# A change to a kernel

A Trainium2 kernel in Tile. Each change is traced through the code before it is run; then its result is given, and at the end why.

## The inputs

From the reference program:

~~~python
D_MODEL = 1024
BATCH = 1
SEQ = 1024
DEPTH = 1
DEC_BATCH = 8
DEC_SEQ = 1
PAST_LEN = 8192
PAGE_SIZE = 128
D_CONV = D_MODEL
CONV_A_WIDTH = 31
D_SSM = D_MODEL
SSM_HEAD_DIM = 64
SSM_HEADS = D_SSM // SSM_HEAD_DIM
SSM_GROUPS = 2
D_STATE = 128
SSM_CONV_WIDTH = 4
SSM_CHUNK = 128
D_XBC = D_SSM + 2 * SSM_GROUPS * D_STATE
D_MIX = D_CONV + D_SSM
D_IN = 2 * D_CONV + D_SSM + D_XBC + SSM_HEADS
D_FF = 2816
FFN_RES_WEIGHT = 0.5
NORM_EPS = 1e-5
kernel_name = "hybrid_conformerconv_ssd_macaron_step"
_first_inputs = setup_inputs
_narrow_inputs = setup_inputs
~~~

The reference program's inputs, by name, type and shape:

~~~text
x_prompt: float32 [1, 1024, 1024]
x_sample: float32 [8, 1, 1024]
state_conv_a: float32 [1, 8, 30, 1024]
state_conv_b: float32 [1, 8, 3, 1536]
state_ssm: float32 [1, 8, 16, 64, 128]
ffn1_norm: float32 [1, 1024]
ffn1_w_gate: float32 [1, 1024, 2816]
ffn1_w_up: float32 [1, 1024, 2816]
ffn1_w_down: float32 [1, 2816, 1024]
mix_norm: float32 [1, 1024]
w_in: float32 [1, 1024, 4624]
conv_dw_w: float32 [1, 31, 1024]
conv_dw_b: float32 [1, 1024]
conv_ln_g: float32 [1, 1024]
conv_ln_b: float32 [1, 1024]
ssm_conv_w: float32 [1, 4, 1536]
ssm_conv_b: float32 [1, 1536]
ssm_dt_bias: float32 [1, 16]
ssm_a_log: float32 [1, 16]
ssm_d: float32 [1, 16]
ssm_norm: float32 [1, 1024]
w_out: float32 [1, 2048, 1024]
ffn2_norm: float32 [1, 1024]
ffn2_w_gate: float32 [1, 1024, 2816]
ffn2_w_up: float32 [1, 1024, 2816]
ffn2_w_down: float32 [1, 2816, 1024]
final_norm: float32 [1024]
~~~

## The kernel

This version passes the check below. Parts that the changes do not touch are left out, as marked.

~~~python
import numpy as np
import concourse.bass as bass
import concourse.tile as tile
from concourse import mybir
F32 = mybir.dt.float32
F32R = mybir.dt.float32r
I32 = mybir.dt.int32
AF = mybir.ActivationFunctionType
ALU = mybir.AluOpType
P = 128
D_ = 1024
KT = 8
FF = 2816
NFT = FF // P
# ... lines 15 to 17 left out
WA = 31
WB = 4
EPS = 1e-5
NPR = 512
# ... lines 22 to 28 stand in the diff
_o = 0
for _n, _w in (
    ("ffn1_norm", 8), ("mix_norm", 8), ("ffn2_norm", 8), ("final_norm", 8),
    ("dw_w", 8 * WA), ("dw_b", 8), ("ln_g", 8), ("ln_b", 8),
    ("sc_w", 12 * WB), ("sc_b", 12), ("ssm_norm", 8), ("dskip", 8),
    ("dt_bias", 16), ("a_log", 16),
):
    _V[_n] = (_o, _w)
    _o += _w
# ... lines 38 to 43 stand in the diff
    n = 1
    for d in x.shape[1:]:
        n *= d
    return n
# ... lines 48 to 53 stand in the diff
        t, e = self.ready[name]
        return t + (eng.own if e is eng else LATENCY)
# ... lines 56 to 69 stand in the diff
    def note(self, eng, reads, write, cost):
        self.settle(reads, write)
        s = max(eng.t, self.used.get(write, 0.0), self.at(write, eng))
        for r in reads:
            s = max(s, self.at(r, eng))
        e = s + cost
        eng.t = eng.free(s, e)
        self.ready[write] = (e, eng)
        for r in reads:
            self.used[r] = max(self.used.get(r, 0.0), e)
    def can(self, eng, names, now, tol, but=None):
        if eng.t > now + eng.ahead:
            return False
        lim = max(eng.t, now) + tol if eng.ahead else now - MARGIN
        for q in self.late:
            if q is but:
                break
            if q[2] in names:
                return False
        return all(self.at(n, eng) <= lim for n in names)
    def pump(self, now):
        again = True
        while again:
            again = False
# ... lines 94 to 100 stand in the diff
    def __init__(self, clk, eng, cost, own, ahead):
        self.clk, self.eng, self.cost, self.own, self.ahead, self.t = clk, eng, cost, own, ahead, 0.0
    def free(self, s, e):
        return e
    def __getattr__(self, op):
        f = getattr(self.eng, op)
        def call(*a, **k):
            aps = [x for x in (*a, *k.values()) if hasattr(x, "shape")]
            out = k["out"] if "out" in k else a[0]
            self.clk.note(self, [named(x) for x in aps if x is not out], named(out), self.cost(op, aps, k))
            return f(*a, **k)
        return call
class Queue(Eng):
    line = 0.0
    def free(self, s, e):
        return s + 0.5
def cost_v(op, aps, k):
    return 0.07 + (0.0062 if op == "reciprocal" else 0.00104) * max(size(x) for x in aps) + 0.06 * any(hasattr(k.get(q), "shape") for q in ("scalar", "scalar1"))
class CostS:
    def __init__(self):
        self.table = None
    def __call__(self, op, aps, k):
        c = 0.095 + 0.00083 * size(k["out"]) + 0.0935 * sum(hasattr(k.get(q), "shape") for q in ("scale", "bias"))
# ... lines 124 to 138 left out
def body(tc, xt0, xt1, vec, tri, eye, hexp, wgu1, wgu2,
# ... lines 140 to 142 left out
    PS = bass.MemoryType.PSUM
    cons = tc.alloc_tile_pool(name="cons", bufs=1)
    wp = tc.alloc_tile_pool(name="wp", bufs=3)
# ... lines 146 to 148 left out
    pm = tc.alloc_tile_pool(name="pm", bufs=4, space=PS)
    px = tc.alloc_tile_pool(name="px", bufs=4, space=PS)
    dr = tc.alloc_tile_pool(name="dr", bufs=1, space=bass.MemoryType.DRAM)
    clk = Clock()
    V = Eng(clk, nc.vector, cost_v, 0.12, AHEAD_V)
    S = Eng(clk, nc.scalar, CostS(), 0.05, AHEAD_S)
    T = Eng(clk, nc.tensor, cost_t, 0.0, 0.0)
    D = Queue(clk, nc.sync, cost_d, 0.0, 0.0)
    A = Queue(clk, nc.scalar, cost_d, 0.0, 0.0)
    G = nc.gpsimd
    uid = [0]
    def store(out, in_):
        clk.defer(D, [in_], out, lambda: D.dma_start(out=out, in_=in_))
    def need(eng, *tiles, banks=0):
        return eng, [named(t) for t in tiles], banks
    def slot(n=SLOT, dt=F32, nm="s"):
        uid[0] += 1
        t = sp.tile([P, SLOT], dt, tag="slot", name=f"{nm}{uid[0]}")
        return t[:, :n]
    def tiny(n, nm="t", dt=F32, bufs=None):
        uid[0] += 1
        return tp.tile([P, n], dt, tag=f"tiny{nm}", name=f"{nm}{uid[0]}", bufs=bufs)
    banks = [[0.0, None] for _ in range(4)]
    def aux():
        uid[0] += 1
        t = px.tile([P, 512], F32, tag="aux", name=f"aux{uid[0]}")
        min((q for q in banks if q[1] is None), key=lambda q: q[0])[1] = t
        return t
    def drop(t):
        q = next(q for q in banks if q[1] is t)
        q[0], q[1] = clk.used.get(named(t), 0.0), None
# ... lines 180 to 197 stand in the diff
    def fmm(out, lhsT, rhs):
        T.matmul(out, lhsT, rhs, start=True, stop=True)
    def tr(out, in_, idn):
        T.transpose(out, in_, idn)
    vc = cons.tile([P, NV], F32, name="vc")
    D.dma_start(out=vc[:, :32], in_=vec[:, :32])
    def vv(nm, i=0, w=1):
        o = _V[nm][0] + i
        return vc[:, o:o + w]
# ... lines 207 to 215 left out
    def constants():
        D.dma_start(out=triu, in_=tri)
        D.dma_start(out=wdt_raw, in_=wdt)
        D.dma_start(out=sext[:, :WB - 1], in_=scb)
        yield need(S, wdt_raw)
        w3 = wdt_raw.rearrange("p (k m) -> p k m", k=KT)
        S.activation(out=wdt_hl[:, :, 0], in_=w3, func=AF.Copy)
        yield need(V, wdt_hl)
        V.tensor_tensor(out=wdt_hl[:, :, 1], in0=w3, in1=wdt_hl[:, :, 0].bitcast(F32), op=ALU.subtract)
        yield need(S, vc)
        S.activation(out=aneg, in_=vv("a_log", 0, 16), func=AF.Exp)
        yield need(V, aneg)
        V.tensor_scalar(out=aneg, in0=aneg, scalar1=-1.0, scalar2=None, op0=ALU.mult)
    uctx = cons.tile([P, KT, WA - 1], F32, name="uctx")
    xctx = cons.tile([P, 12, WB - 1], F32, name="xctx")
    hst = [cons.tile([P, 512], F32, name=f"hst{g}") for g in range(2)]
    xsp = [dr.tile([KT, P, NTOK[h]], F32, name=f"xsp{h}") for h in range(2)]
# ... lines 233 to 257 stand in the diff
        for k in range(nk):
            ah, al = acts[k]
            wh = hi[:, k * m:k * m + m]
            wl = lo[:, k * m:k * m + m]
            for j, (ww, aa) in enumerate(((wh, ah), (wh, al), (wl, ah))):
                for q, (c, n) in zip(ps, blocks or BLOCKS[h]):
                    T.matmul(q[:m, :n], ww, aa[:, c:c + n], start=k == 0 and j == 0, stop=k == nk - 1 and j == 2)
            if k % CHUNK == CHUNK - 1:
                run.step()
    def rsqrt_small(v, n):
# ... lines 268 to 270 left out
        V.tensor_scalar(out=t, in0=v.bitcast(I32), scalar1=1, scalar2=None, op0=ALU.logical_shift_right)
        V.tensor_scalar(out=y.bitcast(I32), in0=t, scalar1=-1, scalar2=0x5F3759DF, op0=ALU.mult, op1=ALU.add)
        for _ in range(3):
            V.scalar_tensor_tensor(out=a, in0=y, scalar=-0.5, in1=y, op0=ALU.mult, op1=ALU.mult)
            V.tensor_tensor(out=a, in0=a, in1=v, op=ALU.mult)
            V.scalar_tensor_tensor(out=y, in0=a, scalar=1.5, in1=y, op0=ALU.add, op1=ALU.mult)
        return y
    def rstd_stat(acc, n, dim):
        nch = -(-n // P)
        ps = aux()
# ... lines 281 to 284 left out
        V.tensor_scalar(out=v, in0=ps[:, :nch], scalar1=1.0 / dim, scalar2=EPS, op0=ALU.mult, op1=ALU.add)
        drop(ps)
        return rsqrt_small(v, nch)
    def spread(y, n):
        pb = [aux()]
# ... lines 290 to 295 left out
    def gather(pb, n, out, scale=1.0):
# ... lines 297 to 300 left out
    def rstd_task(acc, n, dim, out):
        yield need(T, acc, banks=1)
        y = rstd_stat(acc, n, dim)
        yield need(T, y, banks=1 + (n > NPR))
        pb = spread(y, n)
        yield need(S, *pb)
        gather(pb, n, out)
    def add_sq(acc, t, first):
# ... lines 309 to 312 left out
        S.activation(out=q, in_=t, func=AF.Square)
        clk.defer(V, [q], acc, lambda: V.tensor_tensor(out=acc, in0=acc, in1=q, op=ALU.add))
    def rms_task(st, h, gname, spill=None):
        n = NTOK[h]
        rs = slot(n, nm="rs")
        yield from rstd_task(st.acc, n, D_, rs)
        hn = []
        last = None
        for k in range(KT + 1):
            if k < KT:
                yield need(V, st.x[k], rs)
                t = slot(n, nm="hn")
                V.scalar_tensor_tensor(out=t, in0=st.x[k][:, :n], scalar=vv(gname, k), in1=rs, op0=ALU.mult, op1=ALU.mult)
                if spill:
                    store(spill[k], st.x[k][:, :n])
                st.x[k] = None
            if last is not None:
                yield need(S, last)
# ... lines 331 to 336 stand in the diff
        while len(st.x) < min(d + 2, KT):
            t = slot(NTOK[h], nm="x")
            D.dma_start(out=t, in_=src[len(st.x)])
# ... lines 340 to 350 stand in the diff
        def gate(f):
# ... lines 352 to 358 stand in the diff
            if late_norm:
                for q, o, r in each(ps, h, t, st.rs):
                    V.tensor_tensor(out=o, in0=q, in1=r, op=ALU.mult)
                S.activation(out=t, in_=t, func=AF.Silu)
            else:
                for q, o in each(ps, h, t):
                    S.activation(out=o, in_=q, func=AF.Silu)
            return ps
        def up(f):
            def go(w):
                cur["u"] = mmt(h)
                mm3(cur["u"], w, st.hn, h, KT)
            def post():
                t = cur.pop(("t", f))
                for q, o in each(cur.pop("u"), h, t):
                    V.tensor_tensor(out=o, in0=o, in1=q, op=ALU.mult)
                if late_norm:
                    V.tensor_tensor(out=t, in0=t, in1=st.rs, op=ALU.mult)
                hs[f] = split(t, h)
# ... lines 378 to 394 stand in the diff
                    add_sq(st.acc, st.x[d], d == 0)
# ... lines 396 to 402 stand in the diff
            c, m = ((0, TAIL), (TAIL, n - TAIL))[b]
            def go(w):
                if b == 0:
                    kept[d] = w
                cur["d"] = [mmt(1)[0]]
                mm3(cur["d"], kept[d], [hs[f0 + i] for i in range(nf)], h, nf, blocks=((c, m),))
            def post():
                o = st.x[d][:, c:c + m]
                V.scalar_tensor_tensor(out=o, in0=cur["d"][0][:, :m], scalar=0.5, in1=o, op0=ALU.mult, op1=ALU.add)
                if d == 0:
                    st.acc = slot(m, nm="acc")
# ... lines 414 to 422 stand in the diff
                out += [gate(done), up(done)]
                done += 1
            if last and gi == len(groups) - 1:
                out += [end(d, b) for b in range(2) for d in range(KT)]
            else:
                out += [down(gi, d) for d in range(KT)]
        return out
    def win_units(h, st, mx):
        def ready():
            return st.hn is not None
        n = NTOK[h]
        cur = {}
        def mmul(m, post):
# ... lines 436 to 442 stand in the diff
                for q, o in each(cur.pop(KT + i), h, sg):
                    S.activation(out=o, in_=q, func=AF.Sigmoid)
            def post_a():
                sg = cur["sg"]
# ... lines 447 to 449 left out
                else:
                    S.activation(out=u[:, :WA - 1], in_=uctx[:, i, :], func=AF.Copy)
                for q, o, r in each(cur.pop(i), h, u[:, WA - 1:], sg):
                    V.tensor_tensor(out=o, in0=r, in1=q, op=ALU.mult)
                if h == 0:
                    S.activation(out=uctx[:, i, :], in_=u[:, NPR:NPR + WA - 1], func=AF.Copy)
                else:
                    store(ca_p[i], u[:, NPR:NPR + WA - 1])
                mx.u.append(u)
            return [mmul(KT + i, post_b), mmul(i, post_a)]
        def dtu():
            def go(w):
                ps = cur["dt"] = mmt(h)
                for k, (ah, al) in enumerate(st.hn):
                    both = wdt_hl[:, k].rearrange("p j m -> p (j m)")
                    for j, (ww, aa) in enumerate(((both, ah), (both[:, :HEADS], al))):
                        for q, (c, w) in zip(ps, BLOCKS[h]):
                            T.matmul(q[:ww.shape[-1], :w], ww, aa[:, c:c + w], start=k == 0 and j == 0,
                                     stop=k == KT - 1 and j == 1)
                    run.step()
            def post():
# ... lines 471 to 477 stand in the diff
                r = slot(SLOT, nm="xr")
                if h == 0:
                    G.memset(r[:, :WB - 1], 0.0)
                else:
                    S.activation(out=r[:, :WB - 1], in_=xctx[:, i, :], func=AF.Copy)
                for q, o in each(ps, h, r[:, WB - 1:]):
                    S.activation(out=o, in_=q, func=AF.Copy)
                if h == 0:
                    S.activation(out=xctx[:, i, :], in_=r[:, NPR:NPR + WB - 1], func=AF.Copy)
                    S.activation(out=sext[:, WB - 1, i, :], in_=r[:, NPR + WB - 1:NPR + WB - 1 + NS], func=AF.Copy)
                else:
                    store(cb_p[i], r[:, NPR:NPR + WB - 1])
                run.add([taps(i, r)], True)
            return mmul(24 + i, post)
        def taps(i, r):
            yield need(S, r)
            y = slot(n, nm="xc")
            S.activation(out=y[:, :NPR], in_=r[:, :NPR], func=AF.Identity, scale=vv("sc_w", i * WB), bias=vv("sc_b", i))
            if h == 0:
                pr = tiny(NS * WB, "cs").rearrange("p (k b) -> p k b", b=NS)
                yield need(V, sext)
                V.tensor_tensor(out=pr, in0=sext[:, :, i], op=ALU.mult,
                                in1=vv("sc_w", i * WB, WB)[:, :, None].to_broadcast([P, WB, NS]))
# ... lines 501 to 504 left out
            for k in range(1, WB):
                yield need(V, y)
                V.scalar_tensor_tensor(out=y[:, :NPR], in0=r[:, k:k + NPR], scalar=vv("sc_w", i * WB + k),
                                       in1=y[:, :NPR], op0=ALU.mult, op1=ALU.add)
            del r
            yield need(S, y)
            S.activation(out=y, in_=y, func=AF.Silu)
# ... lines 512 to 515 left out
        def zu(i):
            def post():
                z = slot(n, nm="z")
                for q, o in each(cur.pop(16 + i), h, z):
                    S.activation(out=o, in_=q, func=AF.Silu)
                store(zsp[h][i], z)
                mx.z += 1
                if i == KT - 1:
                    st.hn = None
            return mmul(16 + i, post)
        out = []
        for i in range(KT):
            out += glu(i)
        out.append(dtu())
# ... lines 530 to 538 stand in the diff
                if j == 0:
                    reload(st, h, xsp[h], d)
                cur["p"] = mmt(h)
                mm3(cur["p"], w, mx.ysh if j else mx.yah, h, KT)
            def post():
                for q, o in each(cur["p"], h, st.x[d]):
                    V.tensor_tensor(out=o, in0=q, in1=o, op=ALU.add)
                if j:
# ... lines 547 to 562 stand in the diff
        nch = NCH + (h == 0)
        w = nch * HEADS
        yield need(T, mx.dtT, banks=1)
        ps = aux()
# ... lines 567 to 576 left out
        V.tensor_tensor(out=c3(x), in0=p4[:, :, 0], op=ALU.add,
                        in1=vv("dt_bias", 0, 16)[:, None, :].to_broadcast([P, nch, HEADS]))
        yield need(V, x)
        V.tensor_tensor(out=c3(x), in0=c3(x), in1=p4[:, :, 1], op=ALU.add)
        drop(ps)
        yield need(V, x)
        e = tl("de")
        V.scalar_tensor_tensor(out=e, in0=x, scalar=-1.0, in1=x, op0=ALU.mult, op1=ALU.max)
        yield need(S, e)
        S.activation(out=e, in_=e, func=AF.Exp, scale=-1.0)
        yield need(V, e)
        q = tl("dq")
        V.tensor_scalar(out=q, in0=e, scalar1=2.0, scalar2=None, op0=ALU.add)
# ... lines 590 to 592 left out
        V.tensor_tensor(out=e, in0=e, in1=q, op=ALU.mult)
        yield need(V, e)
        V.tensor_tensor(out=q, in0=e, in1=e, op=ALU.mult)
        yield need(V, q)
        p = tl("dp")
        V.tensor_scalar(out=p, in0=q, scalar1=1.0 / 17, scalar2=None, op0=ALU.mult)
# ... lines 599 to 601 left out
        V.tensor_scalar(out=x, in0=x, scalar1=0.0, scalar2=None, op0=ALU.max)
        V.scalar_tensor_tensor(out=p, in0=p, scalar=1.0, in1=e, op0=ALU.add, op1=ALU.mult)
        yield need(V, p)
        mx.dt = tl("dt")
        V.scalar_tensor_tensor(out=mx.dt, in0=p, scalar=2.0, in1=x, op0=ALU.mult, op1=ALU.add)
        yield need(V, mx.dt)
        mx.a = tl("da")
        V.tensor_tensor(out=c3(mx.a), in0=c3(mx.dt), op=ALU.mult,
                        in1=aneg[:, None, :].to_broadcast([P, nch, HEADS]))
        mx.dtT = None
        W = NCH * HEADS
        yield need(T, mx.a, banks=1)
# ... lines 614 to 618 left out
        S.activation(out=acsT[:W], in_=ps[:W, :P], func=AF.Copy)
        store(acsd[h].rearrange("c h t -> (c h) t"), acsT[:W])
        mx.cd = tiny(W, "cd", bufs=1)
        S.activation(out=mx.cd, in_=ps[:, P:P + W], func=AF.Copy)
        drop(ps)
        yield need(T, acsT, banks=1)
# ... lines 625 to 627 left out
        mx.acs = tiny(W, "acs", bufs=1)
        S.activation(out=mx.acs, in_=ps[:, :W], func=AF.Copy)
        drop(ps)
        yield need(V, mx.acs)
        mx.dte = tiny(W, "dte", bufs=1)
        V.tensor_tensor(out=mx.dte, in0=mx.cd, in1=mx.acs, op=ALU.subtract)
        yield need(S, mx.dte)
        S.activation(out=mx.dte, in_=mx.dte, func=AF.Exp)
        S.activation(out=mx.cd, in_=mx.cd, func=AF.Exp)
    def ssd_steps(h, mx):
        def loads(k):
# ... lines 639 to 645 left out
            if h or c:
                ee = rp.tile([P, 4, P], F32, tag="ee", name=f"ee{h}{k}")
                for j in range(2):
                    src = acsd[h][c, g * 8:g * 8 + 8].rearrange("(t j) i -> j t i", j=2)[j]
                    D.dma_start(out=ee[j * HD:(j + 1) * HD], in_=src[None].to_broadcast([HD, 4, P]))
            return ab, ee
        def chunk(k, ab, ee):
# ... lines 653 to 709 left out
            src = yp
# ... lines 711 to 721 left out
            else:
                yield need(V, yo, ee)
                src = slot(512, nm="t1")
# ... lines 725 to 746 left out
    def sample_steps(mx):
        n = NTOK[0]
        o = NCH * HEADS
        yield need(T, mx.dt, mx.a, banks=1)
        ps = aux()
        for j, src in enumerate((mx.dt, mx.a)):
# ... lines 753 to 764 left out
        pb = aux()
# ... lines 766 to 769 left out
        S.activation(out=bc[:NS], in_=pb[:NS], func=AF.Copy)
# ... lines 771 to 780 left out
        S.activation(out=da.rearrange("p (t b) -> p t b", t=KT), in_=ps3[:, :, 1], func=AF.Exp)
# ... lines 782 to 789 left out
        todo = [(g, bh, t) for g in range(2) for bh in range(2) for t in range(g * 4, g * 4 + 4)]
# ... lines 791 to 833 left out
        mx.ya = []
# ... lines 835 to 887 left out
        mx.sum = acc
    def ln_steps(h, mx):
# ... lines 890 to 892 left out
        mx.sum = None
        yield need(T, acc, banks=1 + (h == 0))
        mu = slot(n, nm="mu")
        pb = [aux()]
# ... lines 897 to 912 left out
        rs = slot(n, nm="rs")
# ... lines 914 to 921 left out
    def gate_steps(h, mx):
# ... lines 923 to 941 left out
        for g in range(2):
            rs = slot(n, nm="rs")
# ... lines 944 to 948 left out
    def mix_tasks(h, mx, other):
# ... lines 950 to 960 left out
        def gate():
            yield lambda: mx.ssd_done and (h == 1 or mx.sample_done)
            del mx.xs[KT:]
            yield from gate_steps(h, mx)
            mx.gate_done = True
            yield lambda: other.ffns > h and mx.ya_ready
            mx.ysh = []
            for i in range(KT):
                yield need(S, mx.xs[i])
                mx.ysh.append(split(mx.xs[i], h))
                mx.xs[i] = None
            mx.ys_ready = True
# ... lines 973 to 983 left out
    def final_task(st, acc, yt, c, n, direct=False):
        yield need(T, acc, banks=1)
        y = rstd_stat(acc, n, D_)
        yield need(T, y, banks=1 + (n > NPR))
        pb = spread(y, n)
        rs = pb[0][:, :min(n, NPR)]
        if not direct:
            rs = slot(n, nm="rs")
# ... lines 992 to 1001 left out
    class Runner:
        def __init__(self):
            self.tasks = []
            self.first = []
        def add(self, gens, urgent=False):
            (self.first if urgent else self.tasks).extend([None, g] for g in gens)
        def one(self, tol):
            for tasks in (self.first, self.tasks):
                for tk in tasks:
                    q = tk[0]
                    if callable(q) and not q():
                        continue
                    if isinstance(q, tuple) and not (clk.can(q[0], q[1], T.t, tol) and spare(q[2], T.t)):
                        continue
# ... lines 1016 to 1021 left out
        def step(self):
            clk.pump(T.t)
            while self.one(0.0) or self.one(TOL):
                clk.pump(T.t)
        def until(self, ready):
            tries = 0
            while not ready():
                self.step()
# ... lines 1030 to 1070 stand in the diff
        m.dt_done = m.ssd_done = m.sample_done = m.gate_done = m.ya_ready = m.ys_ready = False
    run = Runner()
    def act(fn):
        return ("act", fn)
# ... lines 1075 to 1086 stand in the diff
        sb.x = []
        for k in range(KT):
            t = slot(NTOK[1], nm="x")
            D.dma_start(out=t, in_=xt1[k])
            sb.x.append(t)
    def first_norm_b():
        load_b()
        def go():
            sb.acc = slot(NTOK[1], nm="acc")
            for k in range(KT):
                yield need(S, sb.x[k])
                add_sq(sb.acc, sb.x[k], k == 0)
            yield from rms_task(sb, 1, "ffn1_norm")
        run.add([go()])
    prog = f1a[:6] + [act(first_norm_b)] + f1a[6:] + [start_norm(sa, 0, "mix_norm")] + f1b[:LEAD]
    prog += [act(lambda: run.add(mix_tasks(0, mx[0], sb)))] + win_units(0, sa, mx[0])
# ... lines 1103 to 1112 stand in the diff
        sa.rs = slot(n, nm="rs")
        sa.late = True
        raw = wp.tile([P, 1024], F32, tag="raw", name="wr0", bufs=RAWS)
# ... lines 1116 to 1130 stand in the diff
            sa.hn.append(split_scaled(sa.x[k], 0, vv("ffn1_norm", k)))
            if k < 2:
                c = slice(k * 512, (k + 1) * 512)
                S.activation(out=hi[:, c], in_=raw[:, c], func=AF.Copy)
                V.tensor_tensor(out=lo[:, c], in0=raw[:, c], in1=hi[:, c].bitcast(F32), op=ALU.subtract)
            if k > 1:
                clk.settle([named(sa.acc)], None)
                add_sq(sa.acc, sa.x[k - 2], k == 2)
        ws = {0: (hi, lo), 1: parts(1, raws.pop(1))}
        for k in (KT - 2, KT - 1):
            add_sq(sa.acc, sa.x[k], False)
        clk.settle([named(ws[1][1])], None)
        clk.settle([named(sa.acc)], None)
        def first_norm():
            yield from rstd_task(sa.acc, n, D_, sa.rs)
# ... lines 1146 to 1184 stand in the diff
SAMPLE_LATE = True
CHUNK = 1
AHEAD_V = 1.3
AHEAD_S = 1.3
# ... lines 1189 to 1191 left out
def prep(inputs):
# ... lines 1193 to 1196 left out
    def tT(a):
        return np.ascontiguousarray(a.T.reshape(-1, P, a.shape[0]))
# ... lines 1199 to 1201 left out
    def cols(v):
        return v.reshape(-1, P).T
    parts = [cols(g[n]) for n in ("ffn1_norm", "mix_norm", "ffn2_norm", "final_norm")]
    parts.append(g["conv_dw_w"].T.reshape(KT, P, WA).transpose(1, 0, 2).reshape(P, -1))
    parts += [cols(g[n]) for n in ("conv_dw_b", "conv_ln_g", "conv_ln_b")]
    parts.append(g["ssm_conv_w"].T.reshape(12, P, WB).transpose(1, 0, 2).reshape(P, -1))
    parts += [cols(g["ssm_conv_b"]), cols(g["ssm_norm"]), cols(np.repeat(g["ssm_d"], HD))]
# ... lines 1209 to 1216 left out
    for i in (1, 2):
        gt = ktile(g[f"ffn{i}_w_gate"])
        up = ktile(g[f"ffn{i}_w_up"])
        d[f"wgu{i}"] = np.ascontiguousarray(np.stack([gt, up], 2))
        d[f"wd{i}"] = ktile(g[f"ffn{i}_w_down"])
    d["win"] = ktile(g["w_in"][:, :36 * P])
    wdt = g["w_in"][:, 36 * P:]
    d["wdt"] = np.ascontiguousarray(wdt.reshape(KT, P, HEADS).transpose(1, 0, 2).reshape(P, -1))
    d["wout"] = ktile(g["w_out"]).reshape(KT, P, 2, 1024)
# ... lines 1226 to 1229 left out
OUTS = {
    "yt0": (KT, P, NTOK[0]), "yt1": (KT, P, NTOK[1]),
# ... lines 1232 to 1234 left out
def post(r):
    y0 = r["yt0"].reshape(D_, -1).T
    y1 = r["yt1"].reshape(D_, -1).T
    c = np.ascontiguousarray
    return (
        c(np.concatenate([y0[:NPR], y1], 0)[None]),
        c(y0[NPR:][:, None, :]),
        c(r["ca_p"].reshape(D_, WA - 1).T[None, None]),
        c(r["cb_p"].reshape(-1, WB - 1).T[None, None]),
        c(r["st_p"].T.reshape(HEADS, HD, P)[None, None]),
        c(r["ca_s"].reshape(D_, WA - 1, NS).transpose(2, 1, 0)[None]),
        c(r["cb_s"].transpose(3, 1, 2, 0).reshape(NS, WB - 1, -1)[None]),
        c(r["st_s"].transpose(2, 1, 0, 3).reshape(NS, HEADS, HD, P)[None]),
    )
# ... lines 1249 to 1255 stand in the diff
        args[k] = nc.dram_tensor(k, a.shape, mybir.dt.from_np(a.dtype), kind="ExternalInput").ap()
    for k, s in OUTS.items():
        args[k] = nc.dram_tensor(k, s, F32, kind="ExternalOutput").ap()
    with tile.TileContext(nc) as tc:
        body(tc, **args)
    r = _run(nc, [arrays], core_ids=[0])
    return post({k: np.array(r.results[0][k]) for k in OUTS})
~~~

## The check

Each version is built for the chip and then run in the instruction-level simulator with its race detector on. The run must end, and the outputs must be finite and agree with the reference within bounds. A version can fail by a data race, a semaphore race, a deadlock, NaN or inf, wrong values, a read of memory that it has not written, or a refusal by the build. The simulator fills memory that was never written with NaN and refuses most reads of bytes that still belong to an earlier tile. Tile gives a tile its slot at its first write; tiles of one tag take their slots in the order in which the code first writes them, while other ready work may be reordered; a deadlock over slots is found when the kernel is built.

## Change 1, to the kernel above

~~~diff
--- before.py
+++ after.py
@@ -22,7 +22,7 @@
 NTOK = (NPR + NS, NPR)
 BLOCKS = (((0, 260), (260, 260)), ((0, 512),))
 GROUPS = (6, 5, 5, 6)
-GROUPS_LAST = (6, 6, 6, 4)
+GROUPS7 = (3, 4, 4, 4, 3, 4)
 SLOT = 552
 NCH = 4
 _V = {}
@@ -38,6 +38,11 @@
 NV = _o
 class State:
     pass
+class Unit:
+    def __init__(self, src, cols, go, post, ready, own=False, fill=None, free=None):
+        self.src, self.cols, self.go, self.post, self.ready = src, cols, go, post, ready
+        self.own, self.fill, self.free = own, fill, free
+        self.rings = 1 if fill else 2 * (src is not None and not own)
 def named(x):
     return (getattr(x, "tensor", None) or x).name
 def size(x):
@@ -48,6 +53,7 @@
 class Clock:
     def __init__(self):
         self.ready, self.used, self.late = {}, {}, []
+        self.count, self.turn = 0, None
     def at(self, name, eng):
         if name not in self.ready:
             return 0.0
@@ -56,14 +62,18 @@
     def reuse(self, new, old):
         self.used[named(new)] = max(self.used.get(named(old), 0.0), self.ready.get(named(old), (0.0,))[0])
     def defer(self, eng, reads, write, fn):
-        self.late.append((eng, [named(r) for r in reads], named(write), fn))
+        self.late.append((eng, [named(r) for r in reads], named(write), fn, self.count))
+        self.count += 1
+    def emit(self, q):
+        was, self.turn = self.turn, q[4]
+        q[3]()
+        self.turn = was
     def settle(self, reads, write):
         i = 0
         while i < len(self.late):
-            eng, r, w, fn = self.late[i]
-            if w in reads or w == write or write in r:
-                self.late.pop(i)
-                fn()
+            _, r, w, _, at = self.late[i]
+            if (w in reads or w == write or write in r) and (self.turn is None or at < self.turn):
+                self.emit(self.late.pop(i))
                 i = 0
             else:
                 i += 1
@@ -94,7 +104,7 @@
             for q in self.late:
                 if self.can(q[0], q[1] + [q[2]], now, 0.0, q):
                     self.late.remove(q)
-                    q[3]()
+                    self.emit(q)
                     again = True
                     break
 class Eng:
@@ -180,18 +190,15 @@
     def spare(n, now):
         return sum(q[1] is None and q[0] <= now for q in banks) >= n
     mms = []
+    def bank():
+        uid[0] += 1
+        t = pm.tile([P, 512], F32, tag="mm", name=f"mm{uid[0]}")
+        if len(mms) >= 4:
+            clk.reuse(t, mms.pop(0))
+        mms.append(t)
+        return t
     def mmt(h, side=False):
-        uid[0] += 1
-        if side:
-            return [aux() for _ in BLOCKS[h]]
-        out = []
-        for b in range(len(BLOCKS[h])):
-            t = pm.tile([P, 512], F32, tag="mm", name=f"mm{uid[0]}_{b}")
-            if len(mms) >= 4:
-                clk.reuse(t, mms.pop(0))
-            mms.append(t)
-            out.append(t)
-        return out
+        return [aux() if side else bank() for _ in BLOCKS[h]]
     def each(ps, h, *tiles):
         for q, (c, n) in zip(ps, BLOCKS[h]):
             yield (q[:, :n], *(t[:, c:c + n] for t in tiles))
@@ -233,25 +240,19 @@
     zsp = [dr.tile([KT, P, NTOK[h]], F32, name=f"zsp{h}") for h in range(2)]
     acsd = [dr.tile([NCH, HEADS, P], F32, name=f"acsd{h}") for h in range(2)]
     bcd = dr.tile([4, NS, P], F32, name="bcd")
-    def split(t, h):
-        n = NTOK[h]
+    def split(t, h, n=None):
+        n = n or NTOK[h]
         hi = slot(n, F32R, "hi")
         lo = slot(n, F32R, "lo")
         S.activation(out=hi, in_=t[:, :n], func=AF.Copy)
         clk.defer(V, [t, hi], lo, lambda: V.tensor_tensor(out=lo, in0=t[:, :n], in1=hi.bitcast(F32), op=ALU.subtract))
         return hi, lo
-    def split_scaled(t, h, scale, late=False):
+    def split_scaled(t, h, scale):
         n = NTOK[h]
         hi = slot(n, F32R, "hi")
         lo = slot(n, F32R, "lo")
         S.activation(out=hi, in_=t[:, :n], func=AF.Copy, scale=scale)
-        def rest():
-            V.scalar_tensor_tensor(out=lo, in0=t[:, :n], scalar=scale, in1=hi.bitcast(F32), op0=ALU.mult,
-                                   op1=ALU.subtract)
-        if late:
-            clk.defer(V, [t, hi], lo, rest)
-        else:
-            rest()
+        V.scalar_tensor_tensor(out=lo, in0=t[:, :n], scalar=scale, in1=hi.bitcast(F32), op0=ALU.mult, op1=ALU.subtract)
         return hi, lo
     def mm3(ps, w, acts, h, nk, m=P, blocks=None):
         hi, lo = w
@@ -331,6 +332,35 @@
                 hn.append(split(last, h))
             last = t
         st.hn = hn
+    def norm7(st, h, gname, rs, whole):
+        n = NTOK[h]
+        m = n // 2
+        st.hn7, tt = [None] * KT, []
+        for k in range(KT // 2):
+            ts = []
+            for j in (k, k + KT // 2):
+                yield need(V, st.x[j], rs)
+                t = slot(n, nm="hn")
+                V.scalar_tensor_tensor(out=t, in0=st.x[j][:, :n], scalar=vv(gname, j), in1=rs, op0=ALU.mult, op1=ALU.mult)
+                yield need(S, t)
+                st.hn7[j] = split(t, h, n if whole or j > k else m)
+                ts.append(t)
+            up, dn = ts
+            a, b = slot(n, nm="t12"), slot(n, nm="t34")
+            yield need(V, up, dn)
+            V.tensor_tensor(out=a[:, :m], in0=up[:, m:], in1=up[:, :m], op=ALU.subtract)
+            V.tensor_tensor(out=b[:, :m], in0=dn[:, m:], in1=up[:, m:], op=ALU.subtract)
+            yield need(V, a)
+            V.tensor_tensor(out=a[:, m:], in0=dn[:, m:], in1=a[:, :m], op=ALU.subtract)
+            yield need(V, a)
+            V.tensor_tensor(out=b[:, m:], in0=dn[:, :m], in1=a[:, m:], op=ALU.subtract)
+            both = []
+            for t in (a, b):
+                yield need(S, t)
+                both.append(split(t, h))
+            tt.append(both)
+            del ts, up, dn, a, b, t
+        st.tt = tt
     def reload(st, h, src, d):
         if d == 0:
             st.x = []
@@ -340,11 +370,11 @@
             st.x.append(t)
     def always():
         return True
-    def ffn_units(h, st, wgu, wd, late_norm=False, rows=None, last=None):
-        groups = GROUPS_LAST if last else GROUPS
+    def ffn_units(h, st, wgu, wd, late_norm=False, rows=None, last=None, plain=None):
+        groups = GROUPS if plain is None else GROUPS7
         starts = [sum(groups[:g]) for g in range(len(groups))]
         def ready():
-            return st.hn is not None and st.normed
+            return st.hn is not None
         n = NTOK[h]
         hs = {}
         cur = {}
@@ -352,7 +382,7 @@
             def go(w, side=False):
                 cur["g", f] = mmt(h, side)
                 mm3(cur["g", f], w, st.hn, h, KT)
-            return (wgu[f][:, 0, :], 1024, go, lambda: post_gate(f), ready)
+            return Unit(wgu[f][:, 0, :], 1024, go, lambda: post_gate(f), ready)
         def post_gate(f):
             t = cur["t", f] = slot(n, nm="sg")
             ps = cur.pop(("g", f))
@@ -378,17 +408,21 @@
                 if f == NFT - 1:
                     st.hn = None
                     st.ffns += 1
-            return (wgu[f][:, 1, :], 1024, go, post, ready)
+            return Unit(wgu[f][:, 1, :], 1024, go, post, ready)
         def down(gi, d):
             f0, nf = starts[gi], groups[gi]
             def go(w):
                 if rows is not None and gi == 0:
                     reload(st, h, rows, d)
-                cur["d"] = mmt(h)
+                side = cur["side"] = plain is not None and h == 0 and spare(2, T.t)
+                cur["d"] = mmt(h, side)
                 mm3(cur["d"], w, [hs[f0 + i] for i in range(nf)], h, nf)
             def post():
                 for q, o in each(cur["d"], h, st.x[d]):
                     V.scalar_tensor_tensor(out=o, in0=q, scalar=0.5, in1=o, op0=ALU.mult, op1=ALU.add)
+                if cur["side"]:
+                    for q in cur["d"]:
+                        drop(q)
                 if gi == len(groups) - 1:
                     if d == 0:
                         st.acc = slot(n, nm="acc")
@@ -396,7 +430,7 @@
                 if d == KT - 1:
                     for i in range(nf):
                         hs.pop(f0 + i)
-            return (wd[d][:, f0 * P:(f0 + nf) * P], nf * P, go, post, always)
+            return Unit(wd[d][:, f0 * P:(f0 + nf) * P], nf * P, go, post, always)
         kept = {}
         def end(d, b):
             f0, nf = starts[-1], groups[-1]
@@ -414,9 +448,115 @@
                 add_sq(st.acc, o, d == 0)
                 if d == KT - 1 and b == 0:
                     last(c, m)
-            return (None if b else wd[d][:, f0 * P:(f0 + nf) * P], nf * P, go, post, always, True)
+            return Unit(None if b else wd[d][:, f0 * P:(f0 + nf) * P], nf * P, go, post, always, own=True)
+        def seven(f):
+            m = n // 2
+            c = {}
+            def prod(j, pb, new):
+                def acts():
+                    if j in (1, 2, 3):
+                        o = m if j == 3 else 0
+                        return [[t[:, o:o + m] for t in st.hn7[k + 4 * (j > 1)]] for k in range(4)]
+                    o = m if j in (4, 6) else 0
+                    return [[t[:, o:o + m] for t in both[j in (4, 7)]] for both in st.tt]
+                def go(w):
+                    if new:
+                        c[pb] = bank()
+                    hi, lo = w
+                    for k, (ah, al) in enumerate(acts()):
+                        wh, wl = hi[:, k * P:(k + 1) * P], lo[:, k * P:(k + 1) * P]
+                        for i, (ww, aa) in enumerate(((wh, ah), (wh, al), (wl, ah))):
+                            T.matmul(c[pb][:, :m], ww, aa, start=new and k + i == 0, stop=k == 3 and i == 2,
+                                     skip_group_check=True)
+                        run.step()
+                return go
+            def add(a, b, op=ALU.subtract):
+                t = slot(512, nm="ws")
+                clk.defer(V, [a, b], t, lambda: V.tensor_tensor(out=t, in0=a, in1=b, op=op))
+                return t
+            def fill(j):
+                def go(raw):
+                    if j == 1:
+                        c["g"] = raw
+                    if j == 5:
+                        g, u = c["g"], raw
+                        c["u"] = u
+                        c[5] = add(u[:, :512], u[:, 512:], ALU.add)
+                        c[6] = add(c[5], g[:, :512])
+                        c[3] = add(g[:, 512:], c[6])
+                        c[7] = add(g[:, :512], u[:, :512])
+                        mine[4].free = [c[7]]
+                    if j in (1, 2):
+                        return c["g"][:, (j - 1) * 512:j * 512]
+                    return c.pop("u")[:, 512:] if j == 4 else c.pop(j)
+                return go
+            def copy(pb, nm, o):
+                if nm not in c:
+                    c[nm] = slot(2 * m, nm=nm)
+                S.activation(out=c[nm][:, o:o + m], in_=c[pb][:, :m], func=AF.Copy)
+            def post(j):
+                if j == 1:
+                    copy("x", "pa", 0)
+                elif j == 5:
+                    copy("y", "pa", m)
+                elif j == 2:
+                    c["t"] = slot(n, nm="sg")
+                    V.tensor_tensor(out=c["t"][:, :m], in0=c.pop("z")[:, :m], in1=c["pa"][:, :m], op=ALU.add)
+                elif j == 6:
+                    copy("x", "pb", 0)
+                elif j == 3:
+                    t = c["t"]
+                    V.tensor_tensor(out=t[:, m:], in0=c.pop("y")[:, :m], in1=c["pb"][:, :m], op=ALU.add)
+                    S.activation(out=t, in_=t, func=AF.Silu)
+                elif j == 7:
+                    V.tensor_tensor(out=c["pb"][:, m:], in0=c["x"][:, :m], in1=c.pop("pa")[:, m:], op=ALU.add)
+                else:
+                    t = c.pop("t")
+                    V.tensor_tensor(out=t[:, :m], in0=t[:, :m], in1=c.pop("x")[:, :m], op=ALU.mult)
+                    V.tensor_tensor(out=t[:, m:], in0=t[:, m:], in1=c.pop("pb")[:, m:], op=ALU.mult)
+                    hs[f] = split(t, h)
+                    c.clear()
+                    if f == NFT - 1:
+                        st.hn = st.hn7 = st.tt = None
+                        st.ffns += 1
+            def unit(j, pb, new=False):
+                src = {1: wgu[f][:, 0, :], 5: wgu[f][:, 1, :]}.get(j)
+                return Unit(src, 1024, prod(j, pb, new), lambda: post(j), lambda: st.tt is not None, fill=fill(j))
+            mine = {1: unit(1, "x", True), 5: unit(5, "y", True), 2: unit(2, "z", True), 6: unit(6, "x"),
+                    3: unit(3, "y"), 7: unit(7, "x"), 4: unit(4, "x")}
+            return mine
+        def sevens():
+            out, todo, old = [], [], None
+            ends = {f0 + nf - 1: gi for gi, (f0, nf) in enumerate(zip(starts, groups))}
+            def downs(k):
+                for _ in range(min(k, len(todo))):
+                    out.append(todo.pop(0))
+            for f in range(plain, NFT):
+                u = seven(f)
+                out.append(u[1])
+                if old:
+                    out.append(old[7])
+                out.extend((u[5], u[2]))
+                if old:
+                    out.append(old[4])
+                    if f - 1 in ends:
+                        todo += [down(ends[f - 1], d) for d in range(KT)]
+                out.extend((u[6], u[3]))
+                left = min(e for e in ends if e >= f) - f + 1
+                downs(-(-len(todo) // left))
+                old = u
+            out.append(old[7])
+            downs(len(todo))
+            return out + [old[4]]
         out = []
         done = 0
+        if plain is not None:
+            for f in range(plain):
+                out += [gate(f), up(f)]
+            out += sevens()
+            if last:
+                return out + [end(d, b) for b in range(2) for d in range(KT)]
+            return out + [down(len(groups) - 1, d) for d in range(KT)]
         for gi, (f0, nf) in enumerate(zip(starts, groups)):
             want = min(NFT, f0 + nf + 1)
             while done < want:
@@ -436,7 +576,7 @@
             def go(w):
                 cur[m] = mmt(h)
                 mm3(cur[m], w, st.hn, h, KT)
-            return (win[m], 1024, go, post, ready)
+            return Unit(win[m], 1024, go, post, ready)
         def glu(i):
             def post_b():
                 sg = cur["sg"] = slot(n, nm="sig")
@@ -471,7 +611,7 @@
                 mx.dtT = slot(n, nm="dtT")
                 for q, o in each(cur.pop("dt"), h, mx.dtT):
                     S.activation(out=o[:2 * HEADS], in_=q[:2 * HEADS], func=AF.Copy)
-            return (None, 0, go, post, ready)
+            return Unit(None, 0, go, post, ready)
         def xbc(i):
             def post():
                 ps = cur.pop(24 + i)
@@ -530,9 +670,8 @@
         out += [xbc(i) for i in range(12)]
         out += [zu(i) for i in range(KT)]
         return out
-    def wout_units(h, st, mx, late_norm=None):
+    def wout_units(h, st, mx):
         n = NTOK[h]
-        hn = []
         cur = {}
         def unit(d, j):
             def go(w):
@@ -547,16 +686,12 @@
                     if d == 0:
                         st.acc = slot(n, nm="acc")
                     add_sq(st.acc, st.x[d], d == 0)
-                    if late_norm:
-                        hn.append(split_scaled(st.x[d], h, vv(late_norm, d), True))
                 if d == KT - 1:
-                    if j and late_norm:
-                        st.hn, st.normed = hn, False
                     if j:
                         mx.ysh = None
                     else:
                         mx.yah = None
-            return (wout[d][:, j, :], 1024, go, post, lambda: (mx.ya_ready, mx.ys_ready)[j])
+            return Unit(wout[d][:, j, :], 1024, go, post, lambda: (mx.ya_ready, mx.ys_ready)[j])
         return [unit(d, j) for j in range(2) for d in range(KT)]
     def dt_steps(h, mx):
         n = NTOK[h]
@@ -1030,41 +1165,52 @@
                 T.t += 0.1
                 tries += 1
                 assert tries < 10000, (self.first, self.tasks)
-    raws_used, parts_used = [], []
+    raws_used, parts_used = [], dict(hi=[], lo=[])
     def weights(i):
-        src, cols = units[i][0], units[i][1]
-        if src is None:
-            return None
+        u = units[i]
         raw = wp.tile([P, 1024], F32, tag="raw", name=f"wr{i}", bufs=RAWS)
         if len(raws_used) >= RAWS:
             old = raws_used.pop(0)
             clk.reuse(raw, old)
         raws_used.append(raw)
-        D.dma_start(out=raw[:, :cols], in_=src)
+        D.dma_start(out=raw[:, :u.cols], in_=u.src)
         return raw
     def parts(i, raw):
+        u = units[i]
+        if u.fill:
+            a = u.fill(raw)
+            w = ring("hi" if halves[0] % 2 else "lo", f"ww{i}")
+            halves[0] += 1
+            hi, lo = w[:, :512], w[:, 512:]
+            clk.defer(S, [a], hi, lambda: S.activation(out=hi, in_=a, func=AF.Copy))
+            def rest():
+                V.tensor_tensor(out=lo, in0=a, in1=hi.bitcast(F32), op=ALU.subtract)
+                if u.free:
+                    clk.settle([named(t) for t in u.free], None)
+                    held[0] -= 2
+            clk.defer(V, [a, hi], lo, rest)
+            return hi, lo
         if raw is None:
             return None
-        cols = units[i][1]
-        if len(units[i]) > 5:
+        cols = u.cols
+        if u.own:
             hi, lo = slot(cols, F32R, "wh"), slot(cols, F32R, "wl")
         else:
-            hi, lo = ring_parts(i)
+            hi, lo = ring("hi", f"wh{i}"), ring("lo", f"wl{i}")
         S.activation(out=hi[:, :cols], in_=raw[:, :cols], func=AF.Copy)
         clk.defer(V, [raw, hi], lo, lambda: V.tensor_tensor(out=lo[:, :cols], in0=raw[:, :cols],
                                                             in1=hi[:, :cols].bitcast(F32), op=ALU.subtract))
         return hi, lo
-    def ring_parts(i):
-        hi = wp.tile([P, 1024], F32R, tag="hi", name=f"wh{i}")
-        lo = wp.tile([P, 1024], F32R, tag="lo", name=f"wl{i}")
-        if len(parts_used) >= 3:
-            for t, old in zip((hi, lo), parts_used.pop(0)):
-                clk.reuse(t, old)
-        parts_used.append((hi, lo))
-        return hi, lo
+    halves, held = [0], [1]
+    def ring(tag, nm):
+        t = wp.tile([P, 1024], F32R, tag=tag, name=nm)
+        if len(parts_used[tag]) >= 3:
+            clk.reuse(t, parts_used[tag].pop(0))
+        parts_used[tag].append(t)
+        return t
     sa, sb = State(), State()
     sa.ffns = sb.ffns = 0
-    sa.normed = sb.normed = True
+    sa.tt = sb.tt = None
     mx = [State(), State()]
     for m in mx:
         m.u, m.xs, m.xn, m.z, m.dtT = [], [None] * 12, 0, 0, None
@@ -1075,12 +1221,12 @@
     f1a = ffn_units(0, sa, wgu1, wd1, late_norm=True)
     f1b = ffn_units(1, sb, wgu1, wd1, rows=xt1)
     f2a = ffn_units(0, sa, wgu2, wd2, rows=xsp[0])
-    f2b = ffn_units(1, sb, wgu2, wd2, late_norm=True,
+    f2b = ffn_units(1, sb, wgu2, wd2, plain=0,
                     last=lambda c, m: run.add([final_task(sb, sb.acc, yt1, c, m)]))
     def late_norm_b():
         rs = slot(NTOK[1], nm="rs")
         yield from rstd_task(sb.acc, NTOK[1], D_, rs)
-        sb.rs, sb.normed = rs, True
+        yield from norm7(sb, 1, "ffn2_norm", rs, False)
     def start_norm(st, h, g):
         return act(lambda: run.add([rms_task(st, h, g, spill=xsp[h])], True))
     def load_b():
@@ -1103,10 +1249,10 @@
     prog += f1b[LEAD:]
     prog += [start_norm(sb, 1, "mix_norm")] + wout_units(0, sa, mx[0])
     prog += [start_norm(sa, 0, "ffn2_norm"), act(lambda: run.add(mix_tasks(1, mx[1], sa)))] + win_units(1, sb, mx[1])
-    prog += f2a[:-8] + wout_units(1, sb, mx[1], "ffn2_norm")
+    prog += f2a[:-8] + wout_units(1, sb, mx[1])
     prog += [act(lambda: run.add([late_norm_b()], True))] + f2a[-8:]
     prog += [act(lambda: run.add([final_task(sa, sa.acc, yt0, 0, NTOK[0])]))] + f2b
-    units = [u for u in prog if u[0] is None or not isinstance(u[0], str)]
+    units = [u for u in prog if isinstance(u, Unit)]
     with tc.manual_schedule():
         n = NTOK[0]
         sa.acc, sa.x, sa.hn = slot(n, nm="acc"), [slot(n, nm="x") for _ in range(KT)], []
@@ -1116,15 +1262,17 @@
         hi = wp.tile([P, 1024], F32R, tag="hi", name="wh0")
         lo = wp.tile([P, 1024], F32R, tag="lo", name="wl0")
         raws_used.append(raw)
-        parts_used.append((hi, lo))
+        parts_used["hi"].append(hi)
+        parts_used["lo"].append(lo)
         S.activation(out=dummy, in_=ones[:, :1], func=AF.Copy)
         for k in range(KT):
             D.dma_start(out=sa.x[k], in_=xt0[k])
             if k < 2:
-                D.dma_start(out=raw[:, k * 512:(k + 1) * 512], in_=units[0][0][:, k * 512:(k + 1) * 512])
+                D.dma_start(out=raw[:, k * 512:(k + 1) * 512], in_=units[0].src[:, k * 512:(k + 1) * 512])
             if k == 4:
                 raws = {1: weights(1)}
         raws[2] = weights(2)
+        loaded = 2
         D.dma_start(out=ident, in_=eye)
         D.dma_start(out=vc[:, 32:], in_=vec[:, 32:])
         for k in range(KT):
@@ -1146,39 +1294,51 @@
             sa.late = False
             yield from constants()
         run.add([first_norm()], True)
-        i = 0
+        i, made = 0, 1
         for u in prog:
-            if isinstance(u[0], str):
+            if isinstance(u, tuple):
                 u[1]()
                 continue
             if ws[i] is not None:
                 clk.settle([named(ws[i][1])], None)
-            for j in range(max(raws, default=i + 2) + 1, min(i + RAWS + 1, len(units))):
-                raws[j] = weights(j)
-            if i + 2 < len(units):
-                ws[i + 2] = parts(i + 2, raws.pop(i + 2))
-            run.until(u[4])
+            while True:
+                j = loaded + 1
+                while j < len(units) and units[j].src is None:
+                    j += 1
+                if j < len(units) and held[0] < (RAWS if units[j].fill else RAWS - 1):
+                    raws[j], loaded = weights(j), j
+                    held[0] += 1
+                    continue
+                j = made + 1
+                if j < len(units) and j <= i + 6 and (j <= loaded or units[j].src is None) and (
+                        sum(v.rings for v in units[i:j + 1]) <= 6):
+                    ws[j], made = parts(j, raws.pop(j, None)), j
+                    if units[j].src is not None and not units[j].fill:
+                        held[0] -= 1
+                    continue
+                break
+            run.until(u.ready)
             if i == 2:
-                u[2](ws.pop(i), True)
+                u.go(ws.pop(i), True)
                 run.until(lambda: not sa.late)
                 for v in units[:2]:
-                    v[3]()
-                for q in u[3]():
+                    v.post()
+                for q in u.post():
                     drop(q)
             else:
-                u[2](ws.pop(i))
+                u.go(ws.pop(i))
                 if i > 2:
-                    u[3]()
+                    u.post()
             i += 1
         run.until(lambda: not run.tasks and not run.first)
         clk.settle([named(yt1)], None)
         for _ in final_task(sb, sb.acc, yt1, TAIL, NTOK[1] - TAIL, direct=True):
             pass
         while clk.late:
-            clk.late.pop(0)[3]()
+            clk.emit(clk.late.pop(0))
     for p_ in (dr, px, pm, tp, rp, sp, wp, cons):
         p_.release()
-SLOTS = 63
+SLOTS = 70
 LEAD = 4
 RAWS = 4
 TAIL = 256
@@ -1249,7 +1409,7 @@
 def kernel(**inputs):
     import concourse.bacc as _bacc
     from concourse.bass_utils import run_bass_kernel_spmd as _run
-    nc = _bacc.Bacc("TRN2", target_bir_lowering=False, num_devices=1)
+    nc = _bacc.Bacc("TRN2", target_bir_lowering=False, num_devices=1, dynamic_dma_scratch_size=1024)
     arrays = {k: np.ascontiguousarray(v) for k, v in prep(inputs).items()}
     args = {}
     for k, a in arrays.items():
~~~

### Trace

1. Hunks in order.
- `GROUPS_LAST` gives way to `GROUPS7 = (3, 4, 4, 4, 3, 4)`, sum 22 = `NFT`.
- `Unit` replaces tuples; `rings` counts 1 for a fill unit, 2 for a ring unit.
- `Clock` gains `count`, `turn`, `emit`: order of deferred emission.
- `bank()` is split out of `mmt`: tag `mm`, 4 banks.
- `split` takes a width; `split_scaled` loses `late`.
- `norm7`: slots `hn`, `t12`, `t34`, `st.hn7`, `st.tt`.
- `ffn_units`: `plain`, `seven`, `sevens`; banks x, y, z, slots `ws`, `pa`, `pb`, `sg`.
- `wout_units` loses the late split.
- `weights`, `parts`, `ring`: tags `raw` (4), `hi`, `lo` (3 each), counter `held`.
- `f2b` runs with `plain=0`; new prefetch loop; `SLOTS` 63 to 70; scratch 1024.

2. Is the algebra right? For h = 1, m = 256. Write G1, G2 = `g[:, :512]`, `g[:, 512:]`, U1, U2 likewise; B11, B12 = `up[:, :m]`, `up[:, m:]`; B21, B22 from `dn`. Then a = [T1 = B12−B11 | T2 = B22−T1], b = [T3 = B22−B12 | B21−T2].
Weights: c5 = U1+U2, c6 = c5−G1, c3 = G2−c6, c7 = G1−U1.
Operands: P1 = G1·B11 (`hn7[k]`, o 0), P2 = G2·B21, P3 = c3·B22, P5 = c5·T1, P6 = c6·T2 (`both[False]`, o m), P7 = c7·T3, P4 = U2·(B21−T2).
- Gate, left: z + `pa[:m]` = P2+P1 = G1B11+G2B21. Correct.
- Gate, right: y (P5+P3) + `pb[:m]` (P1+P6). B11: −c5+G1+c6 = 0. B12: c5−c6 = G1. B22: c3+c6 = G2. Correct.
- Up, right: x (P1+P6+P7) + P5. B11: G1+c6−c5 = 0. B12: −c6−c7+c5 = U1. B22: c6+c7 = U2. Correct.
- Up, left: x = P1+P6+P7+P4. B11: G1+c6−U2 = U1. B12: −c6−c7+U2 = 0. B22: c6+c7−U2 = 0. B21: U2. Correct.
`hn7[k<4]` is split to width m and read only by P1 at o = 0. The norm enters through `rs` in `norm7`, and `late_norm` is off for `f2b`.

3. PSUM accumulation. `start=new and k + i == 0` fires once per bank, and each bank holds one group in columns `:256`. The Trainium skill, "PSUM — Partial Sum Buffer", states that the stop flag changes nothing and that a synchronised read inside a group is allowed, so units 6, 7, 4 add onto x. Copies of x before the next matmul into it are read-then-write pairs on one tile, which Tile orders.

4. Can four `mm` banks hold x, y, z? Unit order: u1, old7, u5, u2, old4, u6, u3. With f = 0: x0, y0, z0 take three banks; z0 ends at post 2, y0 at post 3. With f = 1: x1 is taken with x0 live, then y1, z1: live x0, x1, y1, z1 = 4. z1 needs only the bank of y0 or z0, both finished earlier in program order. Post 2 frees z1, old4 frees x0. Downs come after u3 with only x(f) live; `side` is false for h = 1. At the tail, old4 frees x21 before the `end` units. No cycle, since slots come from the free pool.

5. Weight rings. Before `f2b`, ring units take one `hi` and one `lo` with at most 3 units ahead. Fill units alternate by `halves`, so any six consecutive hold 3 and 3; a down takes one of each. The sum ≤ 6 with alternation leaves an imbalance of at most 1, hence at most 3 per tag in `units[i:j+1]`. Units before i have all their matmuls emitted. First writes are deferred on S, but each new tile needs only a slot from an already emitted unit, so any write order resolves.

6. `held`. After the prologue raws 0 and 1 are consumed, raw 2 is live: `held = [1]` agrees. At i = 0: weights 3, 4 (held 3), parts(2) (held 2), weights 5; rings of units 0..3 = 8 stops. Plain raws are released at `parts`, though the deferred `lo` read may be unemitted; the limit `RAWS - 1` leaves one slack slot.
Fill raws: g and u add 2, and `rest` of unit 4 subtracts 2 after settling c7. Readers of g: units 1, 2, c6, c3, c7; of u: c5, c7, unit 4. Units 1, 2, 6, 3 settle their `lo` before their `go`, and old7 precedes old4, so all are emitted by then.
Does the loop starve? At i = old4(f−1), `settle` at the top drops held from 4 to 2. Up to two downs follow u3(f): each loads at held 2 < 3, then parts lowers it by 1. Then g(f+1), u(f+1) load at held 2 or 3 < 4. If `rest` of unit 4(f) has not run, held stays 4 until i reaches old4(f); units u1, old7, u5, u2 of f+1 have raws loaded or `src` None, so `ws[i]` exists. The downs after u3(f+1) come after that release. The `j <= loaded` test with a `src` None unit is covered by the `or`.

7. Can a raw DMA on the sync queue wait on an unemitted reader? Case: `rest` of 4(f−1) runs early through `pump`; it settles c7, and the `turn` rule lets it emit only older entries, which c5, c6, c3, c7 are (deferred in fill(5)). `rest` of unit 2(f−1) was deferred before that of unit 4 and settled at its own turn of i only; if 4's runs first, held undercounts g(f−1). In order, u2(f−1) lies before u6, u3, u1(f), old7, u5, u2, old4: six units apart exceeds the window unless `j <= i + 6`; u2(f−1) to old4 is distance 7. So unit 4 is made only after u2's `lo` is settled. c3: settled through unit 3's `hi`, at i = u3, distance 5; unit 4 may be made at i = u6 (distance 6). Then c3 could be unemitted while held drops. Unit 4's `hi` needs a ring slot and `can` checks; c3 depends on c6, settled at i = u6. A new raw DMA would then wait for c3 on V, emitted at the next i at the latest; c3 needs no sync DMA behind it, and u6's matmuls need none either, except tasks run in between (`final_task` for `sa`, finished or using deferred stores). No cycle follows from the printed lines.

8. Deferred self-entry. `settle` inside `note` during `emit` is limited to `at < turn`. The `add` for c6 reads c5 (older), emitted first. `named(hi)` equals `named(lo)` for a fill ring tile: `settle([named(ws[i][1])])` pops both entries in list order, `hi` first. In `pump`, `can` blocks `rest` while the older `hi` entry is in `late`. Matmuls read only written halves.

9. `fill(4)`: `mine[4].free` is set in fill(5) of the same f, earlier; `c.pop("u")` and `c["g"]` exist. `c.clear()` in post 4 follows all fills of that f.

10. Space. `sp`: 70 × 552 × 4 = 154,560 B, up 15,456 B. Scratch falls from 16,384 to 1,024, freeing 15,360 B. Net growth 96 B. The other pools are partly left out, so the total cannot be formed. No printed DMA uses `G`; D and A are hardware queues. Slot demand in `f2b`: x 8, `hn7` 16, `tt` 16, `hs` up to about 14, `ws`, `pa`, `pb`, `sg` about 8: near 62 of 70. During `norm7`, `sa.x` 8 and `hs` 12 of `f2a` are live besides, the `hs` freed once the eight downs end; the peak depends on the clock model.

11. Precision: operands are hi/lo split after fp32 sums; the added rounding is a few fp32 ulps amplified by small cancellation. `end` uses `starts[-1]` = 18, nf 4, with `hs[18..21]` present.

12. No certain fault emerged. Possible ones, by rank: slot exhaustion during `norm7` (deadlock at build), the 96 B space growth, then error bounds. The riskiest new access is the continued accumulation onto bank x after its partial sum is copied, closed by `start=new and k + i == 0`. The forecast is a pass.

Verdict before the run: it passes the check (chance of passing: 66 in 100).

### Result

The version deadlocked.

~~~text
DeadlockException: Deadlock detected!
Tile wr531_22581 (needed by I-22582, InstDMACopy from kernel.py::121) is waiting for a slot of tag 'raw' of pool 'wp' (bufs=4); all of that tag's slots are held by wr519_22365, wr528_22533, wr529_22571, wr530_22576.
If the tiles on a line above must be live at the same time, raise bufs= for their tag or give some of them another tag.
  line 1419, in kernel: with tile.TileContext(nc) as tc:
~~~

## Trying a fix

The message says `wr531` finds the four `raw` slots held by `wr519`, `wr528`, `wr529` and `wr530`. Counting `prog`, `f2b` starts at unit 334: 519 is `u[5]` of f = 21, 527 its `old[4]`, and 528 to 535 are the `end` loads. At i = 524 the window reaches 530. Raw 519 still awaits unit 527, so `held` is 2. `own` units have `rings` 0, and `held[0] -= 1` runs right after `parts`, while each `lo` read is only deferred. So 528, 529 and 530 each return `held` to 2, and the DMA of 531 is emitted ahead of the V reads that free a slot. Step 6's slack slot covers one such read, not three. The new loop's early decrement set it off. The count must fall when the read is emitted; the prologue's `parts(1)` then needs a start of 2.

~~~diff
--- before.py
+++ after.py
@@ -1199,8 +1199,10 @@
             hi, lo = ring("hi", f"wh{i}"), ring("lo", f"wl{i}")
         S.activation(out=hi[:, :cols], in_=raw[:, :cols], func=AF.Copy)
-        clk.defer(V, [raw, hi], lo, lambda: V.tensor_tensor(out=lo[:, :cols], in0=raw[:, :cols],
-                                                            in1=hi[:, :cols].bitcast(F32), op=ALU.subtract))
+        def low():
+            V.tensor_tensor(out=lo[:, :cols], in0=raw[:, :cols], in1=hi[:, :cols].bitcast(F32), op=ALU.subtract)
+            held[0] -= 1
+        clk.defer(V, [raw, hi], lo, low)
         return hi, lo
-    halves, held = [0], [1]
+    halves, held = [0], [2]
     def ring(tag, nm):
         t = wp.tile([P, 1024], F32R, tag=tag, name=nm)
@@ -1314,6 +1316,4 @@
                         sum(v.rings for v in units[i:j + 1]) <= 6):
                     ws[j], made = parts(j, raws.pop(j, None)), j
-                    if units[j].src is not None and not units[j].fill:
-                        held[0] -= 1
                     continue
                 break
~~~

Each raw now counts until its last read is emitted, so a new DMA always finds a slot whose readers precede it. Starvation is the new risk: the settle at the top of each unit lowers `held`, so the next down or `end` load is made in time, and g and u follow under the limit of 4. At 525 only 528 loads; 529 and 530 follow at 527. The shifted emission order could still expose slot pressure or a numeric fault that the deadlock hid. Chance of passing: 77 in 100.

The patched version passed the check.

The pass confirms the count: dropping `held` where the `lo` read is emitted cures the fault. It gives up early `raw` loads while such reads are pending. No run tested the hunks alone, and the patched version was not run on a chip. "At 525 only 528 loads; 529 and 530 follow at 527" holds only if `pump` emits no `lo` read sooner. The try's "the settle at the top of each unit lowers `held`" is too wide: it does so only for a loaded plain unit or a unit 4 whose `lo` read is still deferred.

## Why change 1 failed

The rule comes from the check's text on slots and from `RAWS = 4`: once four `raw` tiles hold the slots, a new one is safe where every reader of one of those four is already emitted; ahead of them, it deadlocks if those readers wait for it or for work behind it. Before the change, `settle` on `ws[i][1]` came ahead of the loads, and these stopped at i + 4. So at most the four raws of i + 1 to i + 4 were pending.

On a chip. The build stops while the instructions are being ordered, so no program exists and nothing reaches a chip.

The trace in hindsight. Step 6 saw the fault and closed it: "though the deferred `lo` read may be unemitted; the limit `RAWS - 1` leaves one slack slot". That assumed at most one uncounted raw, and the loop was not run over the last trips. The ring sum does not limit `end` units either, because `2 * (src is not None and not own)` is 0 for them. Its "Up to two downs" is also false: f = 15 and f = 16 have three each.

Step 7's claim that unit 4 "may be made at i = u6" is false: the rings from u6 to old4 sum to at least 7, above 6. The earliest point is i = u3, where c3 is already settled, so that suspicion was empty; the patched version leaves those lines alone. Its "distance 7" from u2(f−1) to old4 is the smallest case, found at the first and the last f. Elsewhere it is 8 or more, and the conclusion drawn from it stands. Its closing "No cycle follows from the printed lines" is false: it looked only at the raws of fill units. The DMA of `wr531`, emitted ahead of the readers that free its slot, deadlocked.

Step 10 omitted the 16 `wh`/`wl` slots of the `end` units, and step 12 did not rank `raw` at all.

To carry over. When a change gates prefetch into a tag by a hand-kept counter, check that the counter drops no earlier than where the last reader is emitted, or that spare slots cover every tile whose reader is still deferred. Run the loop over the final trips and over unit kinds that the other limit counts as zero.
